# A change to a kernel

A Trainium2 kernel in Tile. Each change is traced through the code before it is run; then its result is given, and at the end why.

## The inputs

From the reference program:

~~~python
D_MODEL = 1024
BATCH = 1
SEQ = 512
DEPTH = 2
N_A_LAYERS = DEPTH // 2
N_B_LAYERS = DEPTH - N_A_LAYERS
CONV_WIDTH = 31
DIFF_HEADS = 8
DIFF_HEAD_DIM = 64
DIFF_V_DIM = 2 * DIFF_HEAD_DIM
ROT_DIM = DIFF_HEAD_DIM // 4
ROPE_THETA = 500000.0
Q_BLOCK = 128
MEM_TOKENS = 256
MEM_HEADS = 4
MEM_HEAD_DIM = D_MODEL // MEM_HEADS
FFN_HIDDEN = -(-(8 * D_MODEL) // (3 * 256)) * 256
RMS_EPS = 1e-6
LN_EPS = 1e-5
SUBLN_EPS = 1e-5
kernel_name = "yoco_conformer_conv_diff_attn_memory_trunk"
_drawn_inputs = setup_inputs
def setup_inputs(seed: int = 0) -> dict:
    key = jax.random.key(seed)
    ks = iter(jax.random.split(key, 40))
    f32 = jnp.float32
    def w(shape, fan_in):
        return jax.random.normal(next(ks), shape, f32) * (fan_in ** -0.5)
    def gain(shape):
        return 1.0 + 0.02 * jax.random.normal(next(ks), shape, f32)
    def small(shape, scale=0.01):
        return scale * jax.random.normal(next(ks), shape, f32)
    D, F, A, Bn = D_MODEL, FFN_HIDDEN, N_A_LAYERS, N_B_LAYERS
    QK = DIFF_HEADS * 2 * DIFF_HEAD_DIM
    VW = DIFF_HEADS * DIFF_V_DIM
    x = jax.random.normal(next(ks), (BATCH, SEQ, D), f32)
    mem = jax.random.normal(next(ks), (BATCH, MEM_TOKENS, D), f32)
    offset = jax.random.randint(next(ks), (BATCH, 1), 0, 1024, dtype=jnp.int32)
    positions = (offset + jnp.arange(SEQ, dtype=jnp.int32)[None, :]).astype(jnp.int32)
    return {
        "x": x, "mem": mem, "positions": positions,
        "norm_mix": gain((DEPTH, D)), "norm_mem": gain((DEPTH, D)),
        "norm_ffn": gain((DEPTH, D)), "norm_final": gain((D,)),
        "conv_w_pw1": w((A, D, 2 * D), D), "conv_b_pw1": small((A, 2 * D)),
        "conv_w_dw": w((A, CONV_WIDTH, D), CONV_WIDTH), "conv_b_dw": small((A, D)),
        "conv_ln_g": gain((A, D)), "conv_ln_b": small((A, D)),
        "conv_w_pw2": w((A, D, D), D), "conv_b_pw2": small((A, D)),
        "kv_norm": gain((D,)), "w_k_shared": w((D, QK), D), "w_v_shared": w((D, VW), D),
        "diff_w_q": w((Bn, D, QK), D),
        "diff_lambda_q1": small((Bn, DIFF_HEAD_DIM), 0.1), "diff_lambda_k1": small((Bn, DIFF_HEAD_DIM), 0.1),
        "diff_lambda_q2": small((Bn, DIFF_HEAD_DIM), 0.1), "diff_lambda_k2": small((Bn, DIFF_HEAD_DIM), 0.1),
        "diff_subln_g": gain((Bn, DIFF_V_DIM)), "diff_w_o": w((Bn, VW, D), VW),
        "mem_w_q": w((DEPTH, D, D), D), "mem_w_k": w((DEPTH, D, D), D),
        "mem_w_v": w((DEPTH, D, D), D), "mem_w_o": w((DEPTH, D, D), D),
        "ffn_w_gate": w((DEPTH, D, F), D), "ffn_w_up": w((DEPTH, D, F), D),
        "ffn_w_down": w((DEPTH, F, D), F),
    }
def setup_inputs(seed=0):
    import zlib
    import numpy as np
    out = dict(_drawn_inputs(seed))
    spreads = {}
    factors = {'norm_mix': 3.677,
     'norm_mem': 8.0,
     'norm_ffn': 2.945,
     'norm_final': 7.466,
     'conv_b_pw1': 6.162,
     'conv_b_dw': 2.828,
     'conv_ln_g': 3.051,
     'conv_ln_b': 5.756,
     'conv_b_pw2': 3.124,
     'kv_norm': 4.756,
     'diff_lambda_q1': 5.176,
     'diff_lambda_k1': 7.593,
     'diff_lambda_q2': 3.918,
     'diff_lambda_k2': 6.986,
     'diff_subln_g': 24.281}
    for name, (base, spread) in spreads.items():
        noise = np.random.default_rng([zlib.crc32(name.encode()), seed]).standard_normal(out[name].shape)
        drawn = base * np.exp(spread * noise) if base else spread * noise
        out[name] = __import__('jax').numpy.asarray(drawn.astype(out[name].dtype))
    for name, factor in factors.items():
        out[name] = (out[name] * factor).astype(out[name].dtype)
    return out
~~~

## The kernel

This version passes the check below. Parts that the changes do not touch are left out, as marked.

~~~python
import itertools
import math
from contextlib import ExitStack
from decimal import Decimal, getcontext
import numpy as np
import concourse.bass as bass
import concourse.tile as tile
from concourse import mybir
from concourse.masks import make_identity
from concourse._compat import with_exitstack
F32 = mybir.dt.float32
F32R = mybir.dt.float32r
BF16 = mybir.dt.bfloat16
I32 = mybir.dt.int32
AF = mybir.ActivationFunctionType
ALU = mybir.AluOpType
AX = mybir.AxisListType
PSUM = bass.MemoryType.PSUM
P = 128
D = 1024
KT = D // P
S = 512
NB = S // P
F = 2816
M = 256
CW = 31
H = 8
RMS_EPS = 1e-6
LN_EPS = 1e-5
SUBLN_EPS = 1e-5
LAMBDA_INIT = 0.8 - 0.6 * math.exp(-0.3)
INV_FREQ = [float(np.float32(500000.0 ** (-2 * i / 16))) for i in range(8)]
FFN_GROUPS = [list(range(0, 8)), list(range(8, 16)), list(range(16, 22))]
NEG = -1.0e30
POOL_TAPS = [1, 2, 3, 4, 5, 6]
PE_TAPS = {6: [0, 8, 10, 12, 14, 16], 7: [0, 8, 10, 12, 14, 16, 18, 20, 22, 24, 26, 28]}
WARM = 30
FILL = [4, 5, 2, 2, 1, 2, 2, 6]
getcontext().prec = 60
_PI = Decimal("3.14159265358979323846264338327950288419716939937510582097494459")
def _pieces(value, bits, count):
    out, rest = [], value
    for _ in range(count):
        e = math.floor(math.log2(abs(float(rest))))
        q = Decimal(2) ** (e - bits + 1)
        piece = (rest / q).to_integral_value() * q
        out.append(float(piece))
        rest -= piece
    return out
PERIODS = [(float(1 / p), _pieces(p, bits, count))
           for p, bits, count in ((2 * _PI * 4096, 7, 8), (2 * _PI, 12, 4))]
ROUND = 12582912.0
GLOBAL = {"R": 2, "rs": 2, "ss": 1, "xg": 16}
NSLOT, NBIG = 34, 23
TABLES = {"CT": [32], "ST": [33]}
MEMB = {"e": 4, "sq": 1, "mo": 16}
FFN0B = {"tg": 3, "sg": 3, "tu": 4, "ta": 4, "sq": 2, "ctab": 2, "stab": "ctab", "lq": 2, "lpr": "lq", **TABLES}
FFNB = {"tg": 3, "sg": 3, "tu": 4, "ta": 4, "sq": 2, "gf": 2, "xo": 8}
CONV = {"mkf": 8, "mq": 1, "tg": 2, "sg": 2, "g": 2, "q": 2, "z": "tg", "dq": 2,
        "lss": 1, "msrc": 2, "mks": "msrc", "sq": "dq", "u": 8}
SLOTS = {
    "c": CONV, "c2": CONV, "m0": {"mkf": 8, **MEMB}, "m1": {"fetch": 4, **MEMB}, "f0": FFN0B, "f1": FFNB,
    "d": {"ks": 4, "at": 6, "kr": 1, "sh": 3, "p": 6, "p1": 2, "of": 2, "q": 8, "sq": "sh", **TABLES},
}
MEMG = {"st": 3, "wh": 3, "wl": 3, "mk": 2, "mv": 3, "mq": 4, "mpT": 3}
FFNG = {"st": 4, "wh": 3, "wl": 3, "a": 11}
BIG = {
    "c": {"memx": 4, "st": 5, "wh": 4, "wl": 4, "up": 2, "dg": 2}, "c2": {"memx": 4, "st": 3, "wh": 3, "wl": 3, "sl": 8},
    "m0": MEMG, "m1": MEMG, "f0": FFNG, "f1": FFNG,
    "d": {"st": 3, "wh": 3, "wl": 3, "qs": 2, "o": 7, "vv": 4},
}
MEMP = {"lin": "01", "ms": "23", "out": "04152637", "": "4567"}
FFNP = {"": "01234567"}
CONVP = {"": "0123", "conv": "45", "piv": "67", "silu": "67", "st": "5", "bc": "4", "out": "012356"}
BANKS = {
    "c": CONVP, "c2": CONVP,
    "m0": MEMP, "m1": MEMP, "f0": FFNP, "f1": FFNP,
    "d": {"": "01", "s": "234", "pT": "56", "st": ("pT",), "po": "7", "out": "01234", "q": "01234"},
}
@with_exitstack
def trunk(ctx, tc, xt, memt, rows, taps, pos, norm_final, conv_w_pw1, conv_w_pw2, w_k_shared, w_v_shared,
          diff_w_q, diff_lambda_q1, diff_lambda_k1, diff_lambda_q2, diff_lambda_k2, diff_w_o,
          mem_w_q, mem_w_k, mem_w_v, mem_w_o, ffn_w_gate, ffn_w_up, ffn_w_down, out):
    nc = tc.nc
    V, A, G = nc.vector, nc.scalar, nc.gpsimd
    constp = ctx.enter_context(tc.tile_pool(name="const", bufs=1))
    glob = ctx.enter_context(tc.tile_pool(name="glob", bufs=1))
    dram = ctx.enter_context(tc.tile_pool(name="dram", bufs=1, space=bass.MemoryType.DRAM))
    psum = ctx.enter_context(tc.tile_pool(name="psum", bufs=1, space=PSUM))
    uid = [0]
    cur = {"pinned": False}
    class Products:
        def matmul(self, *args, **kw):
            ins = nc.tensor.matmul(*args, **kw)
            return tc.keep_in_program_order(ins) if cur["pinned"] else ins
        def transpose(self, *args, **kw):
            ins = nc.tensor.transpose(*args, **kw)
            return tc.keep_in_program_order(ins) if cur["pinned"] else ins
    T = Products()
    def nm(s):
        uid[0] += 1
        return f"{s}{uid[0]}"
    def divide(plan, limit):
        slots, n = {}, 0
        for kind, count in plan.items():
            if isinstance(count, list):
                slots[kind] = [count, 0]
            elif not isinstance(count, str):
                slots[kind] = [list(range(n, n + count)), 0]
                n += count
        taken = [i for kind, count in plan.items() if not isinstance(count, str) for i in slots[kind][0]]
        assert len(set(taken)) == len(taken) and max(taken) < limit, (plan, n)
        for kind, other in plan.items():
            if isinstance(other, str):
                slots[kind] = slots[other]
        return slots
    def phase(name):
        banks = {kind: [ids, 0] for kind, ids in BANKS[name].items() if isinstance(ids, str)}
        banks.update({kind: banks[ids[0]] for kind, ids in BANKS[name].items() if not isinstance(ids, str)})
        if cur.get("plan") is not SLOTS[name]:
            cur.update(plan=SLOTS[name], slots=divide(SLOTS[name], NSLOT))
        cur.update(big=divide(BIG[name], NBIG), banks=banks)
    def turn(ring):
        ring[1] += 1
        return ring[0][(ring[1] - 1) % len(ring[0])]
    def const(name, shape, dtype=F32):
        return constp.tile(list(shape), dtype, name=name)
    def tl(name, shape=(P, 512), dtype=F32):
        if name in GLOBAL:
            return glob.tile(list(shape), dtype, tag=name, name=nm(name), bufs=GLOBAL[name])
        if name in cur["big"]:
            return glob.tile(list(shape), dtype, tag=f"big{turn(cur['big'][name])}", name=nm(name), bufs=1)
        return glob.tile(list(shape), dtype, tag=f"slot{turn(cur['slots'][name])}", name=nm(name), bufs=1)
    def pair(name, shape=(P, 512)):
        if name in cur["big"]:
            t = tl(name, [shape[0], 2, *shape[1:]], F32R)
            return t[:, 0], t[:, 1]
        return tl(name, shape, F32R), tl(name, shape, F32R)
    def small(name, shape, dtype=F32):
        return glob.tile(list(shape), dtype, tag="small", name=nm(name), bufs=24)
    def bank(name, shape=(P, 512)):
        b = turn(cur["banks"].get(name) or cur["banks"][""])
        return psum.tile(list(shape), F32, tag=f"bank{b}", name=nm("ps_" + name), bufs=1)
    def f(ap):
        return ap.bitcast(F32)
    ident = const("ident", [P, P])
# ... lines 147 to 155 left out
    G.affine_select(out=mask, in_=mask, pattern=[[-1, P]], compare_op=ALU.is_ge, fill=NEG,
                    base=0, channel_multiplier=1)
# ... lines 158 to 160 left out
    xT = [const(f"xT{t}", [P, S]) for t in range(KT)]
    def pc(name, i=0):
        c = COL[name] + i
        return prm[:, c:c + 1]
    def weights(src, lo=None):
        a, c = src.shape[0] // P, src.shape[1]
        st = tl("st", (P, a, c))
        nc.sync.dma_start(st, src.rearrange("(a p) c -> p a c", p=P))
        wh = tl("wh", (P, a, c), F32R)
        A.copy(wh, st)
        wl = tl("wl", (P, a, c), F32R)
        (lo or V).tensor_tensor(wl, st, f(wh), op=ALU.subtract)
        return wh, wl
    def split(src, name, shape=(P, 512), lo=None):
        h, l = pair(name, shape)
        A.copy(h, src)
        (lo or V).tensor_tensor(l, src, f(h), op=ALU.subtract)
        return h, l
    def split_scaled(src, scale, name, shape=(P, 512)):
        h, l = pair(name, shape)
        cur["hi"] = A.activation(h, src, AF.Copy, scale=scale).ins
        cur["lo"] = V.scalar_tensor_tensor(l, src, scale, f(h), op0=ALU.mult, op1=ALU.subtract).ins
        return h, l
    def mm3(ps, w, xx, start, stop):
        T.matmul(ps, w[0], xx[0], start=start, stop=False)
        T.matmul(ps, w[0], xx[1], start=False, stop=False)
        T.matmul(ps, w[1], xx[0], start=False, stop=stop)
    def mm3t(ps, xx, w, start, stop):
        T.matmul(ps, xx[0], w[0], start=start, stop=False)
        T.matmul(ps, xx[0], w[1], start=False, stop=False)
        T.matmul(ps, xx[1], w[0], start=False, stop=stop)
    def at(pair, *idx):
        return pair[0][idx], pair[1][idx]
    ALLP = slice(None)
    def linear(W, m, xs, ps, lo=None, w=None):
        k = len(xs)
        w = w or weights(W[:k * P, m * P:(m + 1) * P], lo=lo)
        for i in range(k):
            mm3(ps, at(w, ALLP, i), xs[i], i == 0, i == k - 1)
    def products(name, W, xs, cols, lo=None):
        k = len(xs)
        for m in range(KT):
            ps = bank(name)
            if m % cols == 0:
                w = weights(W[:k * P, m * P:(m + cols) * P], lo=lo)
            for i in range(k):
                mm3(ps, at(w, ALLP, i, slice(m % cols * P, (m % cols + 1) * P)), xs[i], i == 0, i == k - 1)
            yield m, ps
    def rsqrt(v, n):
        y = small("ry", [P, n])
        G.tensor_tensor(y, v, mhalf[:, :n], op=ALU.pow)
        b = small("rb", [P, n])
        V.tensor_tensor(b, v, y, op=ALU.mult)
        V.scalar_tensor_tensor(b, b, -0.5, y, op0=ALU.mult, op1=ALU.mult)
        V.scalar_tensor_tensor(y, b, 1.5, y, op0=ALU.add, op1=ALU.mult)
        return y
    def rsqrt_sums(ps, scale, eps):
        v, b, y = ps[:, :, 2], ps[:, :, 3], small("ry", [P, NB])
        V.tensor_scalar(v, ps[:, :, 0], scale, eps, op0=ALU.mult, op1=ALU.add)
        V.tensor_scalar(y.bitcast(I32), v.bitcast(I32), 1, None, op0=ALU.logical_shift_right)
        V.tensor_scalar(y.bitcast(I32), y.bitcast(I32), -1, 0x5F3759DF, op0=ALU.mult, op1=ALU.add)
        for _ in range(3):
            V.tensor_tensor(b, v, y, op=ALU.mult)
            V.scalar_tensor_tensor(b, b, -0.5, y, op0=ALU.mult, op1=ALU.mult)
            V.scalar_tensor_tensor(y, b, 1.5, y, op0=ALU.add, op1=ALU.mult)
        return y
    def token_sums(ps, sq):
        for i in range(NB):
            ins = T.matmul(ps[:, i, 0:2], sq[:, i * P:(i + 1) * P], ones2, start=True, stop=True)
        return ins.ins
    def broadcast_rows(r, ps):
        for i in range(NB):
            ins = T.transpose(ps[:, i * P:(i + 1) * P], r[:, i:i + 1].to_broadcast([P, P]), ident)
        return ins.ins
    class Norm:
        def __init__(self, gain):
            self.gain, self.ss, self.xs = gain, None, []
        def add(self, t, xt):
            self.square(xt)
            self.take(t, xt)
        def square(self, xt):
            if self.ss is None:
                self.ss = tl("ss")
                A.activation(self.ss, xt, AF.Square)
            else:
                q = tl("sq")
                A.activation(q, xt, AF.Square)
                V.tensor_tensor(self.ss, self.ss, q, op=ALU.add)
        def take(self, t, xt):
            self.xs.append(split_scaled(xt, pc(*self.gain(t)), "xg"))
        def finish(self):
            self.sums()
            self.spread()
        def sums(self):
            self.ps = bank("st", [P, NB, 4])
            return token_sums(self.ps, self.ss)
        def spread(self):
            self.r = tl("rs", [P, NB])
            self.rooted = V.tensor_copy(self.r, rsqrt_sums(self.ps, 1.0 / D, RMS_EPS)).ins
            pb = bank("st")
            ins = broadcast_rows(self.r, pb)
            self.R = tl("R")
            A.copy(self.R, pb)
            return ins
    def residual_out(W, ins, norm, bias=None, cols=1, lo=None):
        for m, ps in products("out", W, ins, cols, lo):
            if bias is None:
                V.tensor_tensor(xT[m], ps, xT[m], op=ALU.add)
            else:
                V.scalar_tensor_tensor(xT[m], ps, pc(bias, m), xT[m], op0=ALU.add, op1=ALU.add)
            norm.add(m, xT[m])
        norm.finish()
    def conformer(n1):
# ... lines 274 to 286 left out
        for _ in range(WARM):
            T.matmul(warm[:, :P], identb, mask, start=True, stop=True)
        def gated(j):
# ... lines 290 to 292 left out
            wa = weights(W[:, j * P:(j + 1) * P], lo=lo)
            def product(ps, w, ks):
                for k in ks:
                    mm3(ps, at(w, ALLP, k), n0.xs[k], k == 0, k == KT - 1)
# ... lines 297 to 321 left out
            return lambda: gate(j, pg, pa)
        def gate(j, pg, pa):
            tg, sg, uj = tl("tg"), tl("sg"), tl("u")
            V.tensor_tensor(tg, pg, n0.R, op=ALU.mult)
            cur["gate"] = A.activation(sg, tg, AF.Sigmoid, bias=pc("bpw1", KT + j)).ins
            V.tensor_tensor(pa, pa, n0.R, op=ALU.mult)
            V.scalar_tensor_tensor(uj, pa, pc("bpw1", j), sg, op0=ALU.add, op1=ALU.mult)
            return uj
        wsplit = const("wch", [P, len(PE_TAPS), CW], F32R), const("wcl", [P, len(PE_TAPS), CW], F32R)
        def conv(j):
            def wt(s):
                return wcol[:, j, CW - 1 - s:CW - s]
# ... lines 334 to 363 left out
        def deviations(j, eng):
            V.scalar_tensor_tensor(u[j], pm[0], -2.0, u[j], op0=ALU.mult, op1=ALU.add)
            if j == 0:
                A.activation(ss, u[j], AF.Square)
            else:
                q = tl("dq")
                A.activation(q, u[j], AF.Square)
                eng.tensor_tensor(ss, ss, q, op=ALU.add)
        half = KT // 2
# ... lines 373 to 401 left out
        V.tensor_tensor(pm[0], mq, pm[0], op=ALU.subtract)
        A.activation(q2, pm[0], AF.Square)
        squares = V.scalar_tensor_tensor(ss, q2, -float(D // P), ss, op0=ALU.mult, op1=ALU.add)
        pst = bank("st", [P, NB, 4])
        token_sums(pst, ss)
        pR = bank("bc")
        broadcast_rows(rsqrt_sums(pst, 1.0 / D, LN_EPS), pR)
        with tc.issue_after(squares.ins):
            for j in range(KT):
                V.tensor_tensor(u[j], u[j], pm[0], op=ALU.subtract)
        phase("c2")
        sl = []
        for j in range(KT):
            z, s_ = tl("z"), bank("silu")
            V.tensor_tensor(z, u[j], pR, op=ALU.mult)
            A.activation(s_, z, AF.Silu, scale=pc("lng", j), bias=pc("lnb", j))
            sl.append(split(s_, "sl"))
        with tc.issue_after(centre.ins):
            for _ in kv:
                pass
        residual_out(conv_w_pw2[0], sl, n1, bias="bpw2", lo=G)
    memk, memv = [[], []], [[], []]
    def memory_kv():
        memx = []
        for t in range(0, KT, 2):
            src = tl("msrc", (P, 2, M))
            nc.sync.dma_start(src, memt[t * P:(t + 2) * P, :].rearrange("(a p) m -> p a m", p=P))
            hl = split(src, "memx", (P, 2, M))
            memx += [at(hl, ALLP, 0), at(hl, ALLP, 1)]
        def keep(L, lst, ps):
            if L == 0:
                t = tl("mkf", ps.shape)
                A.copy(t, ps)
            else:
                s_ = tl("mks", list(ps.shape))
                A.copy(s_, ps)
                t = dram.tile(list(ps.shape), F32, name=nm("mkd"))
                nc.sync.dma_start(t, s_)
            lst.append(t)
        for L, m2 in [(L, m2) for L in range(2) for m2 in range(KT // 2)]:
            ps = bank("mk", [P, 2, M])
            for mi in range(2):
                linear(mem_w_k[L], 2 * m2 + mi, memx, ps[:, mi, :], lo=G)
                if mi == 0:
                    yield
            keep(L, memk[L], ps)
            yield
        for L, n in [(L, n) for L in range(2) for n in range(2)]:
            pss = [bank("mv"), bank("mv")]
            for c in range(4):
                w = weights(mem_w_v[L][c * 256:(c + 1) * 256, n * 512:(n + 1) * 512], lo=G)
                for i in range(2):
                    for kk in range(2):
                        k = 2 * c + kk
                        mm3t(pss[i], at(memx[k], ALLP, slice(i * P, (i + 1) * P)), at(w, ALLP, kk),
                             k == 0, k == KT - 1)
                if c < 3:
                    yield
            for i in range(2):
                keep(L, memv[L], pss[i])
            yield
    def memory_attention(L, n, nxt):
        sc = small("sc", [P, NB])
        V.tensor_scalar(sc, n.r, 1.0 / 16.0, None, op0=ALU.mult)
        o, mv = [], []
        def fetch(src, shape):
            if L == 0:
                return src
            t = tl("fetch", shape)
            nc.sync.dma_start(t, src)
            return t
        for h in range(4):
            hl = split(fetch(memk[L][h], (P, 2, M)), "mk", (P, 2, M), lo=G)
            mk = [at(hl, ALLP, 0), at(hl, ALLP, 1)]
            if h % 2 == 0:
                mv = [split(fetch(memv[L][h + mb], (P, 512)), "mv", lo=G) for mb in range(2)]
            q = []
            for m in (2 * h, 2 * h + 1):
                ps = bank("lin")
                linear(mem_w_q[L], m, n.xs, ps)
                q.append(split(ps, "mq"))
            pn = []
            for i2 in range(2):
                ps = bank("ms", [P, 2, M])
                for ii in range(2):
                    i = 2 * i2 + ii
                    for kk in range(2):
                        mm3t(ps[:, ii, :], at(q[kk], ALLP, slice(i * P, (i + 1) * P)), mk[kk], kk == 0, kk == 1)
                mx, nb, su, rc = (small(z, [P, 2]) for z in ("mx", "nb", "su", "rc"))
                V.tensor_reduce(mx, ps, axis=AX.X, op=ALU.max)
# ... lines 492 to 498 left out
                for ii in range(2):
                    V.tensor_scalar(e[:, ii, :], e[:, ii, :], rc[:, ii:ii + 1], None, op0=ALU.mult)
                pn.append(e)
            pT = []
            for mb in range(2):
                ps = bank("mpT")
                for i in range(NB):
                    T.transpose(ps[:, i * P:(i + 1) * P], pn[i // 2][:, i % 2, mb * P:(mb + 1) * P], ident)
                pT.append(split(ps, "mpT"))
            for dd in range(2):
                ps = bank("mo")
                c0 = (h % 2) * M + dd * P
                for mb in range(2):
                    mm3(ps, at(mv[mb], ALLP, slice(c0, c0 + P)), pT[mb], mb == 0, mb == 1)
                o.append(split(ps, "mo"))
        residual_out(mem_w_o[L], o, nxt)
    def gate_up(L, n, fts):
        a = []
        for t in fts:
            pg, pu = bank("gu"), bank("gu")
            linear(ffn_w_gate[L], t, n.xs, pg, lo=G)
            linear(ffn_w_up[L], t, n.xs, pu)
            tg, sg, tu, ta = tl("tg"), tl("sg"), tl("tu"), tl("ta")
            V.tensor_tensor(tg, pg, n.R, op=ALU.mult)
            A.activation(sg, tg, AF.Silu)
            V.tensor_tensor(tu, pu, n.R, op=ALU.mult)
            V.tensor_tensor(ta, tu, sg, op=ALU.mult)
            a.append(split(ta, "a"))
        return a
    def ffn0(n, nxt):
        for fts in FFN_GROUPS:
            a = gate_up(0, n, fts)
            if fts is FFN_GROUPS[0]:
                cur["tables"] = rotary_tables()
                cur["nlam"] = minus_lambda()
                cur["halves"] = half_masks()
            for m in range(KT):
                ps = bank("down")
                linear(ffn_w_down[0][fts[0] * P:(fts[-1] + 1) * P, :], m, a, ps)
                V.tensor_tensor(xT[m], ps, xT[m], op=ALU.add)
                if fts is FFN_GROUPS[-1]:
                    nxt.add(m, xT[m])
        nxt.finish()
    def ffn1(n):
        gf = [tl("gf") for _ in range(2)]
        for i in range(2):
            nc.scalar.dma_start(gf[i], norm_final[i * 512:(i + 1) * 512].unsqueeze(0).to_broadcast([P, 512]))
        xo = [[tl("xo") for _ in range(2)] for _ in range(NB)]
        sums_all = const("sums", [P, NB, 3])
        V.memset(sums_all, 0.0)
        sums = [iter([sums_all[:, i, c:c + 1] for c in range(3)]) for i in range(NB)]
        xg = []
        for fts in FFN_GROUPS:
            a = gate_up(1, n, fts)
            if fts is FFN_GROUPS[0]:
                for c in range(2):
                    for i in range(NB):
                        ps = bank("tr")
                        for t in range(4):
                            T.transpose(ps[:, t * P:(t + 1) * P], xT[4 * c + t][:, i * P:(i + 1) * P], ident)
                        A.copy(xo[i][c], ps)
            last, nk = fts is FFN_GROUPS[-1], len(fts)
            for c in range(2):
                pss = [bank("fin") for _ in range(NB)]
                w = []
                for k in range(0, nk, 2):
                    r0 = (fts[0] + k) * P
                    w.append(weights(ffn_w_down[1][r0:r0 + 2 * P, c * 512:(c + 1) * 512]))
                def product(i, k, z=ALLP, ps=None):
                    mm3t(ps or pss[i][:, z], at(a[k], ALLP, slice(i * P, (i + 1) * P)),
                         at(w[k // 2], ALLP, k % 2, z), k == 0, k == nk - 1)
                def residual(i, ps, z):
                    xi = xo[i][c][:, z]
                    V.tensor_tensor(xi, ps, xi, op=ALU.add)
                    if last:
                        A.activation(tl("sq")[:, z], xi, AF.Square, accum_out=next(sums[i]))
                        (G if c == 0 else V).tensor_tensor(xg[c][i][:, z], xi, gf[c][:, z], op=ALU.mult)
                if not last:
                    for k2 in range(0, nk, 2):
                        for i in range(NB):
                            product(i, k2)
                            product(i, k2 + 1)
                    for i in range(NB):
                        residual(i, pss[i], ALLP)
                    continue
                xg.append([tl("tu" if c else "ta") for _ in range(NB)])
                for i in range(NB):
                    if i < NB - 1 or c == 0:
                        for k in range(nk):
                            product(i, k)
                        residual(i, pss[i], ALLP)
                    else:
                        for z in (slice(0, 256), slice(256, 512)):
                            ps = pss[i] if z.start == 0 else bank("fin")
                            for k in range(nk):
                                product(i, k, z, ps[:, z])
                            residual(i, ps[:, z], z)
                    if c == 1:
# ... lines 597 to 600 left out
                        for z in range(2):
                            if i == NB - 2 and z == 1:
                                A.activation(xo[i][z], xg[z][i], AF.Copy, scale=y)
                            else:
                                V.tensor_scalar(xo[i][z], xg[z][i], y, None, op0=ALU.mult)
                            nc.sync.dma_start(out[0, i * P:(i + 1) * P, z * 512:(z + 1) * 512], xo[i][z])
    def rotary_tables():
        posi, posf = small("posi", [P, NB], I32), small("posf", [P, NB])
        nc.scalar.dma_start(posi, pos)
        V.tensor_copy(posf, posi)
        red, k, s1, s2 = (const(z, [P, NB, 8]) for z in ("red", "kper", "sin1", "sin2"))
        for i in range(8):
            V.tensor_scalar(red[:, :, i], posf, INV_FREQ[i], None, op0=ALU.mult)
        for inv, parts in PERIODS:
            V.tensor_scalar(k, red, inv, None, op0=ALU.mult)
            V.tensor_scalar(k, k, ROUND, None, op0=ALU.add)
            V.tensor_scalar(k, k, -ROUND, None, op0=ALU.add)
            for part in parts:
                V.scalar_tensor_tensor(red, k, -part, red, op0=ALU.mult, op1=ALU.add)
        V.tensor_scalar(red, red, math.pi, -math.pi, op0=ALU.min, op1=ALU.max)
        A.activation(s1, red, AF.Sin)
        A.activation(s2, red, AF.Sin, scale=0.5)
        V.tensor_tensor(s2, s2, s2, op=ALU.mult)
        V.tensor_scalar(s2, s2, -2.0, 1.0, op0=ALU.mult, op1=ALU.add)
        ctab, stab = tl("ctab", (P, NB, P)), tl("stab", (P, NB, P))
        G.memset(ctab, 1.0)
        G.memset(stab, 0.0)
        for c in (0, 8, 64, 72):
            V.tensor_copy(ctab[:, :, c:c + 8], s2)
            V.tensor_scalar(stab[:, :, c:c + 8], s1, 1.0 if c % 64 == 0 else -1.0, None, op0=ALU.mult)
        tabs = []
        for src, name in ((ctab, "CT"), (stab, "ST")):
            ps = bank("st")
            for i in range(NB):
                T.transpose(ps[:, i * P:(i + 1) * P], src[:, i, :], ident)
            dst = tl(name)
            A.copy(dst, ps)
            tabs.append(dst)
        return tabs
    def minus_lambda():
        lq, lpr = tl("lq", (P, 4, 64)), tl("lpr", (P, 2, 64))
        for i, ap in enumerate((diff_lambda_q1, diff_lambda_k1, diff_lambda_q2, diff_lambda_k2)):
            nc.scalar.dma_start(lq[:, i, :], ap.to_broadcast([P, 64]))
        lsum, lexp, nlam = const("lsum", [P, 2]), const("lexp", [P, 2]), const("nlam", [P, 1])
        for i in range(2):
            V.tensor_tensor(lpr[:, i, :], lq[:, 2 * i, :], lq[:, 2 * i + 1, :], op=ALU.mult)
        V.tensor_reduce(lsum, lpr, axis=AX.X, op=ALU.add)
        A.activation(lexp, lsum, AF.Exp)
        V.tensor_tensor(nlam, lexp[:, 1:2], lexp[:, 0:1], op=ALU.subtract)
        V.tensor_scalar(nlam, nlam, -LAMBDA_INIT, None, op0=ALU.add)
        return nlam
    HALF = [slice(0, 64), slice(64, P)]
    def half_masks():
        maskh, identh = (const(z, [P, 2, P], BF16) for z in ("maskh", "identh"))
        for c in range(2):
            for a in range(2):
                G.tensor_copy(maskh[HALF[c], a, :], mask[HALF[a], :])
                G.tensor_copy(identh[HALF[c], a, :], identb[HALF[a], :])
        return maskh, identh
    SWAP = [(i + 8) % 16 if i < 16 else i for i in range(32)]
    def diff_attention(n3, n4):
        CT, ST = cur["tables"]
        nlam = cur["nlam"]
        gsub = const("gsub", [P, 1])
        V.tensor_scalar(gsub, pc("sub"), 1.0 - LAMBDA_INIT, None, op0=ALU.mult)
        V.tensor_tensor(CT, CT, n3.R, op=ALU.mult)
        V.tensor_tensor(ST, ST, n3.R, op=ALU.mult)
        def rope(ps, name):
            src, sin, sh = tl(name), tl("sh"), tl("sh")
            V.tensor_tensor(sin, ps, ST, op=ALU.mult)
            V.tensor_tensor(ps, ps, CT, op=ALU.mult)
            V.stream_shuffle(sh, sin, SWAP)
            V.tensor_tensor(src, ps, sh, op=ALU.add)
            return src
# ... lines 675 to 680 left out
        xs = [split_scaled(xT[t], pc("kv", t), "xg") for t in range(KT)]
        maskh, identh = cur["halves"]
        kp, vp, o, out_ps = {}, {}, {}, {}
        def keys(h):
            def run(w):
                ps = bank("k")
                for i in range(KT):
                    mm3(ps, at(w, ALLP, i), xs[i], i == 0, i == KT - 1)
                    yield 3 * S
                kp[h] = split(rope(ps, "kr"), "ks")
            return (lambda: weights(w_k_shared[:, h * P:(h + 1) * P])), run
        vw = {}
        def values(n, half):
            def load():
                if half == 0:
                    vw[n] = [weights(w_v_shared[c * 512:(c + 1) * 512, n * 256:(n + 1) * 256]) for c in range(2)]
                return vw[n]
# ... lines 698 to 713 left out
        def early(m2):
            def run(w):
                for m in (2 * m2, 2 * m2 + 1):
                    ps = bank("part")
                    for i in range(4):
                        mm3(ps, at(w, ALLP, i, slice(m % 2 * P, (m % 2 + 1) * P)), o[i], i == 0, i == 3)
                        yield 3 * S
                    V.tensor_tensor(xT[m], ps, xT[m], op=ALU.add)
            return (lambda: weights(diff_w_o[0][:4 * P, m2 * 256:(m2 + 1) * 256])), run
        def late(m2, ms, heads):
            def run(w):
                for m in ms:
                    if heads[0] == 4:
                        out_ps[m] = bank("out"), w
                    for i in heads:
                        mm3(out_ps[m][0], at(w, ALLP, i - 4, slice(m % 2 * P, (m % 2 + 1) * P)), o[i],
                            i == 4, i == 7)
                        yield 3 * S
            return (lambda: weights(diff_w_o[0][4 * P:, m2 * 256:(m2 + 1) * 256])), run
        HELD = 5
# ... lines 734 to 736 left out
        held = [[m for m in (2 * m2, 2 * m2 + 1) if m < HELD] for m2 in range(3)]
        units += [late(m2, ms, (4, 5)) for m2, ms in enumerate(held)]
        units += [((lambda m=ms[0]: out_ps[m][1]), late(m2, ms, (6,))[1]) for m2, ms in enumerate(held)]
        def stream(units):
            w = units[0][0]()
            for n, (_, run) in enumerate(units):
                nxt = units[n + 1][0]() if n + 1 < len(units) else None
                yield from run(w)
                w = nxt
        COLS = 16 * 24 * 256 + 6 * 24 * S + 8 * 12 * S + HELD * 9 * S
        dense, owed = stream(units), [0.0]
        def spend(share):
            owed[0] += share * COLS / (H + 1)
            while owed[0] > 0:
                n = next(dense, None)
                if n is None:
                    break
                owed[0] -= n
        class Head:
            def __init__(self, h):
                self.h = h
                self.q = split_scaled(qr[h], 0.125, "qs")
                self.an = [None] * NB
                self.su = small("su", [P, NB, 2])
                self.at = [None] * NB
            def scores(self, i):
                if i == 1:
                    both = [bank("s", [P, 2, 256]) for _ in range(2)]
                    self.products(1, [z[:, 1, :] for z in both])
                    self.products(0, [z[:, 0, :] for z in both])
                    self.softmax(1, [z[:, 1, :] for z in both])
                    self.softmax(0, [z[:, 0, :] for z in both])
                else:
                    pss = [bank("s")[:, :(i + 1) * P] for _ in range(2)]
                    self.products(i, pss)
                    self.softmax(i, pss)
            def products(self, i, pss):
                w = (i + 1) * P
                N = max(w, 256)
# ... lines 776 to 785 left out
            def softmax(self, i, pss):
                w = (i + 1) * P
                p = [tl("p"), tl("p1")]
                nb, cf = small("nb", [P, 2]), small("cf", [P, 1])
                for c in range(2):
                    V.tensor_reduce(nb[:, c:c + 1], pss[c][:, :w], axis=AX.X, op=ALU.max, negate=True)
                    A.activation(p[c][:, :w], pss[c][:, :w], AF.Exp, bias=nb[:, c:c + 1],
                                 accum_out=self.su[:, i, c:c + 1])
                V.reciprocal(cf, self.su[:, i, 1:2])
                V.tensor_scalar(cf, cf, self.su[:, i, 0:1], nlam, op0=ALU.mult, op1=ALU.mult)
                V.scalar_tensor_tensor(p[0][:, :w], p[1][:, :w], cf, p[0][:, :w], op0=ALU.mult, op1=ALU.add)
                self.an[i] = p[0]
# ... lines 798 to 811 left out
            def attend(self, kb):
                if kb == 0:
                    self.po = bank("po")
                z = self.h % 2 * P
                mm3(self.po[:, min(kb, 2) * P:], at(vp[self.h // 2], ALLP, kb, slice(z, z + P)), self.at[kb],
                    kb == 0, kb == NB - 1)
                if kb == NB - 1:
                    sq, self.of = tl("sq"), tl("of")
                    A.activation(sq, self.po, AF.Square)
                    A.copy(self.of, self.po)
                    self.sq = sq
            def sums(self):
                ps = bank("st", [P, NB, 2])
                token_sums(ps, self.sq)
                e, v = small("oe", [P, NB]), small("ov", [P, NB])
                s0 = self.su[:, :, 0]
                V.scalar_tensor_tensor(e, s0, SUBLN_EPS, s0, op0=ALU.mult, op1=ALU.mult)
                V.scalar_tensor_tensor(v, ps[:, :, 0], 1.0 / P, e, op0=ALU.mult, op1=ALU.add)
                self.ry = rsqrt(v, NB)
            def spread(self):
                pr = bank("st")
                broadcast_rows(self.ry, pr)
                V.scalar_tensor_tensor(self.of, self.of, gsub, pr, op0=ALU.mult, op1=ALU.mult)
                o[self.h] = split(self.of, "o")
# ... lines 836 to 838 left out
        for _ in stream([keys(0), keys(1)]):
            pass
        PLAN = ((0, "S3"), (.05, "T0"), (0, "T1"), (.13, "N"), (.03, "S2"), (.10, "A0"), (0, "T2"), (.12, "R"),
                (.08, "S1"), (.08, "A1"), (0, "T3"), (.12, "A2"), (.12, "A3"), (.17, ""))
        LAST = ((0, "T0"), (0, "T1"), (.10, "N"), (.06, "A0"), (0, "T2"), (.08, "A1"), (0, "T3"), (.06, "R"), (.04, "A2"),
# ... lines 844 to 883 left out
_PARAMS = [("mix", "norm_mix"), ("mem", "norm_mem"), ("ffn", "norm_ffn"), ("bpw1", "conv_b_pw1"),
           ("bdw", "conv_b_dw"), ("lng", "conv_ln_g"), ("lnb", "conv_ln_b"), ("bpw2", "conv_b_pw2"),
           ("kv", "kv_norm"), ("sub", "diff_subln_g")]
_COUNT = {"mix": 16, "mem": 16, "ffn": 16, "bpw1": 16, "sub": 1}
COL, ROWS = {}, 0
for _name, _ in _PARAMS:
    COL[_name] = ROWS
    ROWS += _COUNT.get(_name, 8)
_PLAIN = ["norm_final", "conv_w_pw1", "conv_w_pw2", "w_k_shared", "w_v_shared",
          "diff_w_q", "diff_lambda_q1", "diff_lambda_k1", "diff_lambda_q2", "diff_lambda_k2", "diff_w_o",
          "mem_w_q", "mem_w_k", "mem_w_v", "mem_w_o", "ffn_w_gate", "ffn_w_up", "ffn_w_down"]
_INS = ["xt", "memt", "rows", "taps", "pos"] + _PLAIN
def layout(inputs):
    a = {n: np.asarray(inputs[n]) for n in _PLAIN}
    a["xt"] = np.asarray(inputs["x"])[0].T
    a["memt"] = np.asarray(inputs["mem"])[0].T
    a["rows"] = np.concatenate([np.asarray(inputs[n]).reshape(-1, P) for _, n in _PARAMS]).T
    a["taps"] = np.asarray(inputs["conv_w_dw"])[0].reshape(CW, KT, P).transpose(2, 1, 0)
    a["pos"] = np.asarray(inputs["positions"]).reshape(NB, P).T
    return {n: np.ascontiguousarray(a[n]) for n in _INS}
def build(shapes):
    import concourse.bacc as bacc
    nc = bacc.Bacc("TRN2", target_bir_lowering=False, num_devices=1, dynamic_dma_scratch_size=1024)
    args = []
    for name in _INS:
        shape, dt = shapes[name]
        args.append(nc.dram_tensor(f"in_{name}_dram", shape, mybir.dt.from_np(dt), kind="ExternalInput").ap())
    args.append(nc.dram_tensor("out_0_dram", (1, S, D), F32, kind="ExternalOutput").ap())
    with tile.TileContext(nc, schedule_with_timeline_sim=True) as tc:
        trunk(tc, *args)
    return nc
def kernel(**inputs):
    from concourse.bass_utils import run_bass_kernel_spmd
    a = layout(inputs)
    nc = build({n: (a[n].shape, a[n].dtype) for n in _INS})
    r = run_bass_kernel_spmd(nc, [{f"in_{n}_dram": a[n] for n in _INS}], core_ids=[0])
    return r.results[0]["out_0_dram"]
~~~

## The check

Each version is built for the chip and then run in the instruction-level simulator with its race detector on. The run must end, and the outputs must be finite and agree with the reference within bounds. A version can fail by a data race, a semaphore race, a deadlock, NaN or inf, wrong values, a read of memory that it has not written, or a refusal by the build. The simulator fills memory that was never written with NaN and refuses most reads of bytes that still belong to an earlier tile. Tile gives a tile its slot at its first write; tiles of one tag take their slots in the order in which the code first writes them, while other ready work may be reordered; a deadlock over slots is found when the kernel is built. The race detector takes semaphore waits and drains, with what follows from them, as order. Queue order serves between TensorE's matmuls and transposes, except in the row-tile case below; on another engine it does not order a compute instruction's write after an earlier compute instruction's read, whatever the distance. It also counts as data races, when nothing orders them, two engines on one PSUM bank and 32-partition quadrant, reads included; two matmuls from different row tiles of one tiling mode into one bank and quadrant; and two Pool instructions in which different Q7 cores both read or both write the same 16 partitions, the cores being counted from each operand's start partition. A wait on an engine's compute instruction covers its earlier compute instructions. Most reads of SBUF or PSUM bytes last written under another tensor's name are refused, padding included.

## Change 1, to the kernel above

~~~diff
--- before.py
+++ after.py
@@ -30,7 +30,8 @@
 SUBLN_EPS = 1e-5
 LAMBDA_INIT = 0.8 - 0.6 * math.exp(-0.3)
 INV_FREQ = [float(np.float32(500000.0 ** (-2 * i / 16))) for i in range(8)]
-FFN_GROUPS = [list(range(0, 8)), list(range(8, 16)), list(range(16, 22))]
+FFN_GROUPS = [list(range(0, 6)), list(range(6, 12)), list(range(12, 18)), list(range(18, 22))]
+PLAIN_PAIRS = 1
 NEG = -1.0e30
 POOL_TAPS = [1, 2, 3, 4, 5, 6]
 PE_TAPS = {6: [0, 8, 10, 12, 14, 16], 7: [0, 8, 10, 12, 14, 16, 18, 20, 22, 24, 26, 28]}
@@ -54,23 +55,23 @@
 NSLOT, NBIG = 34, 23
 TABLES = {"CT": [32], "ST": [33]}
 MEMB = {"e": 4, "sq": 1, "mo": 16}
-FFN0B = {"tg": 3, "sg": 3, "tu": 4, "ta": 4, "sq": 2, "ctab": 2, "stab": "ctab", "lq": 2, "lpr": "lq", **TABLES}
-FFNB = {"tg": 3, "sg": 3, "tu": 4, "ta": 4, "sq": 2, "gf": 2, "xo": 8}
+FFNB = {"xop": 16, "raw": 13, "sg": 2, "p5": 1, "sq": "xop"}
 CONV = {"mkf": 8, "mq": 1, "tg": 2, "sg": 2, "g": 2, "q": 2, "z": "tg", "dq": 2,
         "lss": 1, "msrc": 2, "mks": "msrc", "sq": "dq", "u": 8}
 SLOTS = {
-    "c": CONV, "c2": CONV, "m0": {"mkf": 8, **MEMB}, "m1": {"fetch": 4, **MEMB}, "f0": FFN0B, "f1": FFNB,
+    "c": CONV, "c2": CONV, "m0": {"mkf": 8, **MEMB, "ctab": 3, "stab": "ctab", "lq": "ctab", "lpr": "ctab", **TABLES},
+    "m1": {"fetch": 4, **MEMB}, "f0": {**FFNB, **TABLES}, "f1": {**FFNB, "gf": 2, "fx": "xop"},
     "d": {"ks": 4, "at": 6, "kr": 1, "sh": 3, "p": 6, "p1": 2, "of": 2, "q": 8, "sq": "sh", **TABLES},
 }
 MEMG = {"st": 3, "wh": 3, "wl": 3, "mk": 2, "mv": 3, "mq": 4, "mpT": 3}
-FFNG = {"st": 4, "wh": 3, "wl": 3, "a": 11}
+FFNG = {"w": 15, "a": 8, "xh": "a"}
 BIG = {
     "c": {"memx": 4, "st": 5, "wh": 4, "wl": 4, "up": 2, "dg": 2}, "c2": {"memx": 4, "st": 3, "wh": 3, "wl": 3, "sl": 8},
     "m0": MEMG, "m1": MEMG, "f0": FFNG, "f1": FFNG,
     "d": {"st": 3, "wh": 3, "wl": 3, "qs": 2, "o": 7, "vv": 4},
 }
 MEMP = {"lin": "01", "ms": "23", "out": "04152637", "": "4567"}
-FFNP = {"": "01234567"}
+FFNP = {"": "45670123"}
 CONVP = {"": "0123", "conv": "45", "piv": "67", "silu": "67", "st": "5", "bc": "4", "out": "012356"}
 BANKS = {
     "c": CONVP, "c2": CONVP,
@@ -464,6 +465,10 @@
         sc = small("sc", [P, NB])
         V.tensor_scalar(sc, n.r, 1.0 / 16.0, None, op0=ALU.mult)
         o, mv = [], []
+        if L == 0:
+            cur["tables"] = rotary_tables()
+            cur["nlam"] = minus_lambda()
+            cur["halves"] = half_masks()
         def fetch(src, shape):
             if L == 0:
                 return src
@@ -512,29 +517,133 @@
                     mm3(ps, at(mv[mb], ALLP, slice(c0, c0 + P)), pT[mb], mb == 0, mb == 1)
                 o.append(split(ps, "mo"))
         residual_out(mem_w_o[L], o, nxt)
-    def gate_up(L, n, fts):
-        a = []
-        for t in fts:
-            pg, pu = bank("gu"), bank("gu")
-            linear(ffn_w_gate[L], t, n.xs, pg, lo=G)
-            linear(ffn_w_up[L], t, n.xs, pu)
-            tg, sg, tu, ta = tl("tg"), tl("sg"), tl("tu"), tl("ta")
-            V.tensor_tensor(tg, pg, n.R, op=ALU.mult)
-            A.activation(sg, tg, AF.Silu)
-            V.tensor_tensor(tu, pu, n.R, op=ALU.mult)
-            V.tensor_tensor(ta, tu, sg, op=ALU.mult)
-            a.append(split(ta, "a"))
+    HS = S // 2
+    def wtile(src):
+        a, c = src.shape[0] // P, src.shape[1]
+        st = tl("raw", (P, a, c))
+        nc.sync.dma_start(st, src.rearrange("(a p) c -> p a c", p=P))
+        return split(st, "w", (P, a, c))
+    def block_operands(n):
+        shape = (P, 2, HS)
+        def blocks(half):
+            xb = [tl("xh", (P, 2, 2, HS)) for _ in range(2)]
+            for i in range(4):
+                t = 4 * half + i
+                V.scalar_tensor_tensor(xb[i // 2][:, :, i % 2, :], xT[t].rearrange("p (l c) -> p l c", l=2),
+                                       pc(*n.gain(t)), n.R.rearrange("p (l c) -> p l c", l=2),
+                                       op0=ALU.mult, op1=ALU.mult)
+            return [[xb[i][:, l] for i in range(2)] for l in range(2)]
+        def operand(name, tiles):
+            return [split(t, name, shape) for t in tiles]
+        def minus(dst, a, b):
+            for d, p, q in zip(dst, a, b):
+                V.tensor_tensor(d, p, q, op=ALU.subtract)
+        b11, b12 = blocks(0)
+        yield operand("xop", b11)
+        both = tl("xh", (P, 2, 2, HS))
+        t = [both[:, i] for i in range(2)]
+        minus(t, b12, b11)
+        yield operand("xop", t)
+        b21, b22 = blocks(1)
+        minus(t, b22, t)
+        yield operand("xop", t)
+        yield operand("xop", b21)
+        minus(b12, b22, b12)
+        yield operand("xg", b12)
+        yield operand("xg", b22)
+        minus(b21, b21, t)
+        yield operand("xg", b21)
+    def block_weights(W, t):
+        shape = (P, KT // 2, P)
+        def raw(j, half):
+            st = tl("raw", shape)
+            src = W[half * D // 2:(half + 1) * D // 2, (t + j) * P:(t + j + 1) * P]
+            nc.sync.dma_start(st, src.rearrange("(a p) c -> p a c", p=P))
+            return st
+        a11 = raw(0, 0)
+        yield split(a11, "w", shape)
+        a21, a22, s1 = raw(1, 0), raw(1, 1), tl("raw", shape)
+        V.tensor_tensor(s1, a21, a22, op=ALU.add)
+        yield split(s1, "w", shape)
+        V.tensor_tensor(a21, a11, a21, op=ALU.subtract)
+        V.tensor_tensor(a11, s1, a11, op=ALU.subtract)
+        yield split(a11, "w", shape)
+        a12 = raw(0, 1)
+        yield split(a12, "w", shape)
+        yield split(a21, "w", shape)
+        V.tensor_tensor(a12, a12, a11, op=ALU.subtract)
+        yield split(a12, "w", shape)
+        yield split(a22, "w", shape)
+    def gate_up_pair(L, xo, t):
+        ws = [block_weights(W, t) for W in (ffn_w_gate[L], ffn_w_up[L])]
+        a = [pair("a") for _ in range(2)]
+        def product(ps, p, start):
+            for z in range(2):
+                w = next(ws[z])
+                for k in range(KT // 2):
+                    x = at(xo[p][k // 2], ALLP, k % 2)
+                    for i, (l, r) in enumerate(((0, 0), (0, 1), (1, 0))):
+                        T.matmul(ps[:, z, :], w[l][:, k], x[r], start=start and z == k == i == 0,
+                                 stop=z == 1 and k == KT // 2 - 1 and i == 2, skip_group_check=True)
+        def block(ps, j, l):
+            sg = tl("sg", (P, HS))
+            A.activation(sg, ps[:, 0, :], AF.Silu)
+            V.tensor_tensor(ps[:, 1, :], ps[:, 1, :], sg, op=ALU.mult)
+            h, lw = (z[:, l * HS:(l + 1) * HS] for z in a[j])
+            A.copy(h, ps[:, 1, :])
+            V.tensor_tensor(lw, ps[:, 1, :], f(h), op=ALU.subtract)
+        c11, p5, c12, c22, c21 = (bank("gu", [P, 2, HS]) for _ in range(5))
+        product(c11, 0, True)
+        A.copy(c12, c11)
+        product(p5, 1, True)
+        s5 = tl("p5", (P, 2, HS))
+        A.copy(s5, p5)
+        product(c12, 2, False)
+        A.copy(c22, c12)
+        product(c11, 3, False)
+        block(c11, 0, 0)
+        product(c22, 4, False)
+        A.copy(c21, c22)
+        product(c12, 5, False)
+        V.tensor_tensor(c22, c22, s5, op=ALU.add)
+        block(c22, 1, 1)
+        V.tensor_tensor(c12, c12, s5, op=ALU.add)
+        block(c12, 0, 1)
+        product(c21, 6, False)
+        block(c21, 1, 0)
         return a
+    def gate_up_plain(L, n, t):
+        ps = [bank("gu"), bank("gu")]
+        for p, W in zip(ps, (ffn_w_gate[L], ffn_w_up[L])):
+            w = [wtile(W[c * D // 2:(c + 1) * D // 2, t * P:(t + 1) * P]) for c in range(2)]
+            for k in range(KT):
+                mm3(p, at(w[k // 4], ALLP, k % 4), n.xs[k], k == 0, k == KT - 1)
+        sg = tl("sg")
+        V.tensor_tensor(ps[0], ps[0], n.R, op=ALU.mult)
+        A.activation(sg, ps[0], AF.Silu)
+        V.tensor_tensor(ps[1], ps[1], n.R, op=ALU.mult)
+        V.tensor_tensor(ps[1], ps[1], sg, op=ALU.mult)
+        return split(ps[1], "a")
+    def gate_up(L, n):
+        xo = None
+        for fts in FFN_GROUPS:
+            a = []
+            for t in fts[::2]:
+                if t < 2 * PLAIN_PAIRS:
+                    a += [gate_up_plain(L, n, t), gate_up_plain(L, n, t + 1)]
+                else:
+                    xo = xo or list(block_operands(n))
+                    a += gate_up_pair(L, xo, t)
+            yield fts, a
     def ffn0(n, nxt):
-        for fts in FFN_GROUPS:
-            a = gate_up(0, n, fts)
-            if fts is FFN_GROUPS[0]:
-                cur["tables"] = rotary_tables()
-                cur["nlam"] = minus_lambda()
-                cur["halves"] = half_masks()
+        for fts, a in gate_up(0, n):
             for m in range(KT):
+                if m % 2 == 0:
+                    w = [wtile(ffn_w_down[0][t * P:(t + 2) * P, m * P:(m + 2) * P]) for t in fts[::2]]
                 ps = bank("down")
-                linear(ffn_w_down[0][fts[0] * P:(fts[-1] + 1) * P, :], m, a, ps)
+                for k in range(len(fts)):
+                    mm3(ps, at(w[k // 2], ALLP, k % 2, slice(m % 2 * P, (m % 2 + 1) * P)), a[k],
+                        k == 0, k == len(fts) - 1)
                 V.tensor_tensor(xT[m], ps, xT[m], op=ALU.add)
                 if fts is FFN_GROUPS[-1]:
                     nxt.add(m, xT[m])
@@ -543,30 +652,30 @@
         gf = [tl("gf") for _ in range(2)]
         for i in range(2):
             nc.scalar.dma_start(gf[i], norm_final[i * 512:(i + 1) * 512].unsqueeze(0).to_broadcast([P, 512]))
-        xo = [[tl("xo") for _ in range(2)] for _ in range(NB)]
+        xo = [[xT[4 * c + i] for c in range(2)] for i in range(NB)]
         sums_all = const("sums", [P, NB, 3])
         V.memset(sums_all, 0.0)
         sums = [iter([sums_all[:, i, c:c + 1] for c in range(3)]) for i in range(NB)]
         xg = []
-        for fts in FFN_GROUPS:
-            a = gate_up(1, n, fts)
+        for fts, a in gate_up(1, n):
             if fts is FFN_GROUPS[0]:
                 for c in range(2):
+                    turned = []
                     for i in range(NB):
                         ps = bank("tr")
                         for t in range(4):
-                            T.transpose(ps[:, t * P:(t + 1) * P], xT[4 * c + t][:, i * P:(i + 1) * P], ident)
-                        A.copy(xo[i][c], ps)
+                            T.matmul(ps[:, t * P:(t + 1) * P], xT[4 * c + t][:, i * P:(i + 1) * P], ident,
+                                     start=t == 0, stop=t == 3, is_transpose=True, skip_group_check=True)
+                        turned.append(ps)
+                    for i in range(NB):
+                        A.copy(xo[i][c], turned[i])
             last, nk = fts is FFN_GROUPS[-1], len(fts)
             for c in range(2):
                 pss = [bank("fin") for _ in range(NB)]
-                w = []
-                for k in range(0, nk, 2):
-                    r0 = (fts[0] + k) * P
-                    w.append(weights(ffn_w_down[1][r0:r0 + 2 * P, c * 512:(c + 1) * 512]))
+                w = [wtile(ffn_w_down[1][t * P:(t + 1) * P, c * 512:(c + 1) * 512]) for t in fts]
                 def product(i, k, z=ALLP, ps=None):
                     mm3t(ps or pss[i][:, z], at(a[k], ALLP, slice(i * P, (i + 1) * P)),
-                         at(w[k // 2], ALLP, k % 2, z), k == 0, k == nk - 1)
+                         at(w[k], ALLP, 0, z), k == 0, k == nk - 1)
                 def residual(i, ps, z):
                     xi = xo[i][c][:, z]
                     V.tensor_tensor(xi, ps, xi, op=ALU.add)
@@ -581,7 +690,7 @@
                     for i in range(NB):
                         residual(i, pss[i], ALLP)
                     continue
-                xg.append([tl("tu" if c else "ta") for _ in range(NB)])
+                xg.append([tl("fx") for _ in range(NB)])
                 for i in range(NB):
                     if i < NB - 1 or c == 0:
                         for k in range(nk):
~~~

### Trace

1. Hunks in order.
 - `FFN_GROUPS` becomes four groups of 6, 6, 6 and 4 tiles, and `PLAIN_PAIRS = 1` is new.
 - The slot plans change: `FFNB` is xop 16, raw 13, sg 2, p5 1. `m0` gains `ctab` 3 and the tables. `f1` gains gf 2 and `fx`.
 - `FFNG` becomes `{"w": 15, "a": 8, "xh": "a"}`; the FFN bank order becomes "45670123".
 - `memory_attention(0, ...)` now builds the tables, lambda and half masks.
 - `gate_up` is replaced by `wtile`, `block_operands`, `block_weights`, `gate_up_pair`, `gate_up_plain` and a generator.
 - `ffn0` and `ffn1` use them; `xo` in `ffn1` becomes the `xT` tiles, and `xg` uses "fx".

2. Plan sums. f0: 16+13+2+1 = 32, plus fixed 32 and 33. f1: 32+2 = 34. m0: 8+4+1+16+3 = 32, plus 32 and 33. Big: 15+8 = 23. The assertion `max(taken) < limit` holds for each. Slot shapes stay at 2 KiB and big shapes at 4 KiB: `raw` is 4·128 or 2·256 or 1·512 floats, `w` is a pair of those, and `xh` is 2·2·256 floats. No growth per slot.

3. Tables. Can CT and ST survive from m0 to d? Slots 32 and 33 are reserved in m0, f0 and d, and the f0 rings stop at 31. The 3-slot `ctab` ring takes ctab, stab, lq, then lpr on ctab's slot, after ctab's transposes. Those transposes do not depend on lpr, so this closes.

4. Operand legality. `V.tensor_tensor(ps[:, 1, :], ps[:, 1, :], sg, ...)` has one PSUM input, and so do `c22 + s5` and `ps[0] * n.R`. G is given no PSUM here. `A.copy(c12, c11)` reads and writes fp32 PSUM, which ScalarE may do.

5. Accumulating onto a ScalarE seed: `product(c12, 2, False)` follows `A.copy(c12, c11)` with no `first_mm`. The Trainium skill (PSUM) states that engine writes leave the has_written bits alone, and that a matmul without `first_mm` adds only where the bit is set. Which bits does each seeded bank have? In the first pair the ring "45670123" gives plain gates 4,5 and 6,7 (two tiles, two banks each), then c11=0, p5=1, c12=2, c22=3, c21=4.
 Bank 4 was last written by plain gate 0 over 512 columns. Banks 2 and 3 took "out" products of 512 columns in `MEMP` ("04152637"), while `st` falls on 4567. All bits are set there. Within c11, only `start and z == k == i == 0` clears, after which z=1 overwrites and sets. The first pair closes.

6. `xg` reuse. `block_operands` takes three operands × two tiles × (h, l) = 12 of the 16 `xg` buffers, which hold `n.xs`. The readers of `n.xs` are the plain matmuls of t=0 and t=1, which come earlier and depend on nothing later. The operand list then lives until the last pair. No cycle shows here.

7. The ring shared by "a" and "xh". In `divide`, `slots[kind] = slots[other]` makes "xh" the very same list as "a", including its counter, with eight tags of `bufs=1`. Count the turns of the first group `range(0, 6)`, with t = 0, 2, 4.
 - t=0 is below `2 * PLAIN_PAIRS` = 2: `split(ps[1], "a")` runs twice. `pair` takes one big tile each, so turns 0 and 1 hold a[0] and a[1].
 - t=2: `xo = xo or list(block_operands(n))` runs whole. `blocks(0)` takes two xh tiles, turns 2 and 3. `both` takes turn 4. `blocks(1)` takes turns 5 and 6.
 - Then `a = [pair("a") for _ in range(2)]`: turn 7 for a[2], turn 8 for a[3]. Turn 8 mod 8 is position 0, the tag of a[0].
 - t=4: turns 9 and 10 are positions 1 and 2, for a[4] and a[5]. Position 1 is the tag of a[1]; position 2 held an xh tile that is already spent.
 The result does not depend on where the ring starts: eight turns separate a[0] from a[3].

8. Is a[0] free by then? Its readers are in `ffn0`: `for k in range(len(fts))` with `mm3(ps, ..., a[k], ...)`, for every m from 0 to 7. The generator yields `fts, a` only after all six tiles, so these reads are later in the code than the first write of a[3]. a[0]'s tile is released only after all of its accessors, the m=7 product included.
 a[3] is first written in `block(c22, 1, 1)` by `A.copy(h, ps[:, 1, :])`, and needs the slot of a[0]. Each m's group needs a[3] at k=3.

9. Could reordering rescue it, with all eight k=0 products issued before a[3] is written? Each m takes its own `bank("down")`, one tag per bank, so eight products need all eight banks. c22 holds one bank until `block(c22, 1, 1)` has copied it into a[3], and c21 holds another until `block(c21, 1, 0)` writes a[3]'s other half. The m tiles that turn to those two banks cannot get them first.
 A bank in use by an earlier m is not released either, since that m's group ends with k=5, beyond k=3. So a[3] waits for a[0]'s release, a[0]'s release waits for the m products in the banks of c22 and c21, and those wait for a[3]. The cycle is closed on every order.

10. Does some later group differ? Group 1 (t = 6, 8, 10) takes six a tiles and no xh tiles, which fits in eight. So only the group that mixes plain pairs with the operand build is over: 6 live a tiles, plus 5 xh turns, is 11 turns over 8 tags. `ffn1` uses the same `gate_up` and has the same first group.

11. Remaining places. `wtile` in `ffn0` takes 3 tiles per two m, and in `ffn1` 6 per c, against 15 `w`; both fit. In `ffn1`, the four turned banks are written before any `A.copy` into `xT`, and c=0 touches xT[0..3] only, so a half's transposes precede its overwrite. `fx` falls on the xop ring after the last pair. Part of `ffn1` is left out and the verdict does not rest on it. The in-place `minus` calls read the operand that they overwrite elementwise at the same address; the Winograd sums need no further test once the build stops.

12. Weighing. The bank bits, plan sums and table slots examined close. The shared "a"/"xh" ring does not: a[3] needs the slot of a[0], which is still to be read by down products that themselves need a[3]. It is certain on every schedule, and is found while the kernel is built, before any value is computed. The forecast is a slot deadlock.

Verdict before the run: it deadlocks (chance of passing: 4 in 100).

### Result

The version deadlocked.

~~~text
DeadlockException: Deadlock detected!
Tile gf2014_11281 (needed by I-11283, InstDMACopy from kernel.py::654) is waiting for a slot of tag 'slot32' of pool 'glob' (bufs=1); all of that tag's slots are held by CT435_2613.
Tile gf2015_11282 (needed by I-11284, InstDMACopy from kernel.py::654) is waiting for a slot of tag 'slot33' of pool 'glob' (bufs=1); all of that tag's slots are held by ST437_2620.
Tile a695_3867 (needed by I-4093, InstTensorCopy from kernel.py::593) is waiting for a slot of tag 'big15' of pool 'glob' (bufs=1); all of that tag's slots are held by a648_3708.
Tile a730_4136 (needed by I-4294, InstTensorCopy from kernel.py::593) is waiting for a slot of tag 'big16' of pool 'glob' (bufs=1); all of that tag's slots are held by a660_3786.
Tile raw846_4940 (needed by I-4941, InstDMACopy from kernel.py::561) is waiting for a slot of tag 'slot17' of pool 'glob' (bufs=1); all of that tag's slots are held by raw805_4633.
Tile raw849_4959 (needed by I-4960, InstDMACopy from kernel.py::561) is waiting for a slot of tag 'slot19' of pool 'glob' (bufs=1); all of that tag's slots are held by raw809_4668.
Tile raw856_5017 (needed by I-5018, InstDMACopy from kernel.py::561) is waiting for a slot of tag 'slot22' of pool 'glob' (bufs=1); all of that tag's slots are held by raw813_4689.
Tile raw858_5034 (needed by I-5035, InstDMACopy from kernel.py::561) is waiting for a slot of tag 'slot23' of pool 'glob' (bufs=1); all of that tag's slots are held by raw814_4691.
Tile raw879_5190 (needed by I-5191, InstDMACopy from kernel.py::561) is waiting for a slot of tag 'slot25' of pool 'glob' (bufs=1); all of that tag's slots are held by raw820_4747.
Tile ps_down773_4441 (needed by I-4442, InstMatmult from kernel.py::95) is waiting for a slot of tag 'bank3' of pool 'psum' (bufs=1); all of that tag's slots are held by ps_gu699_3871.
[cut]
~~~

## Trying a fix

Steps 7 to 9 found this. In the message `a695` waits for `big15`, position 0 of the a ring, held by `a648`; `ps_down773` waits for `bank3`, held by `ps_gu699`. The first group needs 11 ring positions; `w` can cede three, keeping lookahead and plan total.

~~~diff
--- before.py
+++ after.py
@@ -65,5 +65,5 @@
 }
 MEMG = {"st": 3, "wh": 3, "wl": 3, "mk": 2, "mv": 3, "mq": 4, "mpT": 3}
-FFNG = {"w": 15, "a": 8, "xh": "a"}
+FFNG = {"w": 12, "a": 11, "xh": "a"}
 BIG = {
     "c": {"memx": 4, "st": 5, "wh": 4, "wl": 4, "up": 2, "dg": 2}, "c2": {"memx": 4, "st": 3, "wh": 3, "wl": 3, "sl": 8},
~~~

The first group takes turns 0 to 10, so its six `a` tiles never meet; later groups take six and reuse tiles whose down products come earlier in the code. The sum stays 23. `w` falls to 12, which still holds the six tiles of each of two `c` in `ffn1`. Slots 32 and 33 free after attention. The remaining risk is what the deadlock hid: values from the seeded banks and Winograd sums, whose signs and written bits check out. Chance of passing: 77 in 100.

The patched version passed the check.

The pass confirms that 11 tags remove the cycle in both FFN phases; the patched version was not run on a chip. The patch cures the fault. Its cause says "keeping lookahead", but `w` falls from 15 tags to 12, so lookahead on weights shrinks. The forecast's "later groups take six" is false of the last, `range(18, 22)`, which takes four. "Slots 32 and 33 free after attention" rests on phase calls left out. No other place needed mending.

## Why change 1 failed

The rule comes from the check: a slot is given at first write, and tiles of one tag are first written in code order. With `bufs=1`, a tile that gets a tag again waits for all accessors of its holder, the last reader included. That reader may stand later in the code, since other ready work may be reordered, but it must be able to run without the new tile, both for its operands and for its own slots. Before the change `a` had 11 tags to itself and no group drew more than eight, so the readers of one group came before the next draw on any of its tags.

The build stops while the instructions are being ordered, so no program exists and nothing reaches a chip.

The trace in hindsight. Step 7 decided it, with the bank part of the cycle in steps 8 and 9; these steps hold. Step 1 is wrong that `f1` gains `gf` 2, since the old `FFNB` already gave it. Step 5 tested only the first pair for seeded bits; the later pairs and `ffn1` went untested. The patched version keeps those seeds, the table slots, the in-place differences and the `xT` reuse, so its pass settles these doubts for the check. Step 11 weighed the weights against 15 `w`; its three and six tiles also fit in 12. No second fault showed.

To carry over. When temporaries share a slot ring with results that stay live for a whole group, count the turns in code order from the first live result to the last; temporaries drawn in between can bring the ring back onto a tile whose readers come later. It is a deadlock where those readers in turn wait for the new tile, as the down products do here through `a[3]` and the banks.
